# A change to a kernel

A Trainium2 kernel in raw Bass for eight cores. Each change is traced through the code before it is run; then its result is given, and at the end why.

## The inputs

From the reference program:

~~~python
D_MODEL = 1024
BATCH = 8
SEQ = 2048
DEPTH = 4
GRID_W = 64
HEAD_DIM = 64
N_Q_HEADS = 8
N_KV_HEADS = 2
Q_GROUP = N_Q_HEADS // N_KV_HEADS
ATTN_DIM = N_Q_HEADS * HEAD_DIM
KV_DIM = N_KV_HEADS * HEAD_DIM
Q_BLOCK = 128
ROPE_THETA = 10000.0
ROPE_AXIS_DIM = HEAD_DIM // 2
CONV_HEADS = 8
CONV_DIM = CONV_HEADS * HEAD_DIM
IN_DIM = ATTN_DIM + 2 * KV_DIM + 3 * CONV_DIM
MIX_DIM = ATTN_DIM + CONV_DIM
POOL_WINDOWS = (2, 4, 8, 16)
POOL_GROUP = D_MODEL // len(POOL_WINDOWS)
D_FF = 2816
N_EVEN = (DEPTH + 1) // 2
N_ODD = DEPTH // 2
RMS_EPS = 1e-6
kernel_name = "hybrid_attn_shortconv_pool_convffn_encoder"
def setup_inputs(seed: int = 0) -> dict:
    key = jax.random.key(seed)
    ks = jax.random.split(key, 12)
    f32 = jnp.float32
    x = jax.random.normal(ks[0], (BATCH, SEQ, D_MODEL), f32)
    norm_g = 1.0 + 0.05 * jax.random.normal(ks[1], (DEPTH, 4, D_MODEL), f32)
    mix_w_in = jax.random.normal(ks[2], (N_EVEN, D_MODEL, IN_DIM), f32) * D_MODEL ** -0.5
    q_norm_g = 1.0 + 0.05 * jax.random.normal(ks[3], (N_EVEN, HEAD_DIM), f32)
    k_norm_g = 1.0 + 0.05 * jax.random.normal(ks[4], (N_EVEN, HEAD_DIM), f32)
    sconv_w = jax.random.normal(ks[5], (N_EVEN, 3, CONV_DIM), f32) * 3 ** -0.5
    mix_w_out = jax.random.normal(ks[6], (N_EVEN, MIX_DIM, D_MODEL), f32) * MIX_DIM ** -0.5
    pool_w = jax.random.normal(ks[7], (N_ODD, len(POOL_WINDOWS), POOL_GROUP, POOL_GROUP), f32) * POOL_GROUP ** -0.5
    pool_scale = 1.0 + 0.1 * jax.random.normal(ks[8], (N_ODD, D_MODEL), f32)
    ffn_w_up = jax.random.normal(ks[9], (DEPTH, D_MODEL, 2 * D_FF), f32) * D_MODEL ** -0.5
    ffn_conv_w = jax.random.normal(ks[10], (DEPTH, 3, 2 * D_FF), f32) * 3 ** -0.5
    ffn_w_down = jax.random.normal(ks[11], (DEPTH, D_FF, D_MODEL), f32) * D_FF ** -0.5
    return {"x": x, "norm_g": norm_g, "mix_w_in": mix_w_in, "q_norm_g": q_norm_g,
            "k_norm_g": k_norm_g, "sconv_w": sconv_w, "mix_w_out": mix_w_out,
            "pool_w": pool_w, "pool_scale": pool_scale, "ffn_w_up": ffn_w_up,
            "ffn_conv_w": ffn_conv_w, "ffn_w_down": ffn_w_down}
~~~

## The kernel

This version passes the check below. Parts that the changes do not touch are left out, as marked.

~~~python
import itertools
from contextlib import ExitStack
import numpy as np
import concourse.bass as bass
import concourse.mybir as mybir
from concourse.bass_utils import run_bass_kernel_spmd
F32 = mybir.dt.float32
BF16 = mybir.dt.bfloat16
AF = mybir.ActivationFunctionType
ALU = mybir.AluOpType
S = 2048
D = 1024
NCH = 8
DFF = 2816
NFC = 22
DEPTH = 4
# ... lines 17 to 19 left out
SB_END = 229344
GR = 32
PERM64 = np.array([(d + 16) if (d % 32) < 16 else (d - 16) for d in range(64)])
POOL_W = (2, 4, 8, 16)
# ... lines 24 to 27 left out
        self.off = {}
    def add(self, name, ncols):
        self.off[name] = self.n
# ... lines 31 to 47 left out
    for gi in range(4):
# ... lines 49 to 52 left out
PL = make_prm_layout()
def fm(vec, nchunk):
    return np.ascontiguousarray(vec.reshape(nchunk, 128).T)
def pack_prm(norm_g, q_norm_g, k_norm_g, sconv_w, pool_scale, ffn_conv_w):
    prm = np.zeros((128, PL.n), np.float32)
# ... lines 58 to 77 left out
    for o_ in range(2):
        o = PL.off[f"psc{o_}"]
        prm[:, o:o + 8] = fm(pool_scale[o_], 8)
    for gi in range(4):
# ... lines 82 to 113 left out
    for base in (768 + 512, 768 + 1024, 768):
# ... lines 115 to 122 left out
def pack_w_out(w):
    return np.ascontiguousarray(w.reshape(8, 128, 8, 128).transpose(2, 1, 0, 3).reshape(8, 128, 1024))
def pack_w_up(w):
    u = w[:, :DFF].reshape(8, 128, NFC, 128)
    g = w[:, DFF:].reshape(8, 128, NFC, 128)
# ... lines 128 to 134 stand in the diff
    __slots__ = ("ap", "space", "lo", "hi", "p0", "p1")
    def __init__(self, ap, space, lo, hi, p0, p1):
        self.ap, self.space, self.lo, self.hi, self.p0, self.p1 = ap, space, lo, hi, p0, p1
class Buf:
    def __init__(self, t, space, off, ncols, es):
        self.t, self.space, self.off, self.ncols, self.es = t, space, off, ncols, es
    def __call__(self, c0, c1, p0=0, p1=128):
# ... lines 142 to 179 left out
class Prog:
# ... lines 181 to 183 left out
        self.sb_top = SB_BASE
# ... lines 185 to 188 left out
        self.at = {"sb": [[set() for _ in range(nsb)] for _ in range(2)],
                   "ps": [[set() for _ in range(nps)] for _ in range(2)]}
# ... lines 191 to 194 left out
        self.bias = 0
    def alloc(self, ncols, dtype, name=None):
        es = 4 if dtype == F32 else 2
        nbytes = (ncols * es + 31) // 32 * 32
        off = self.sb_top
        self.sb_top += nbytes
        assert self.sb_top <= SB_END, f"SBUF overflow {self.sb_top}"
        self.nbuf += 1
        t = self.nc.alloc_sbuf_tensor_at(f"{name or 'b'}_{self.nbuf}", [128, ncols], dtype, offset=off)
        return Buf(t, "sb", off, ncols, es)
    def alloc_at(self, off, ncols, dtype, name=None):
        es = 4 if dtype == F32 else 2
        self.nbuf += 1
        t = self.nc.alloc_sbuf_tensor_at(f"{name or 'b'}_{self.nbuf}", [128, ncols], dtype, offset=off)
        return Buf(t, "sb", off, ncols, es)
# ... lines 210 to 223 left out
    def add(self, eng, fn, reads=(), writes=(), dma=None, cost=100.0, table=None):
# ... lines 225 to 232 left out
        op.eng = eng
# ... lines 234 to 365 left out
    def emit(self):
        nc = self.nc
        with ExitStack() as st:
# ... lines 369 to 377 left out
            for eng in by_eng:
                seen = {}
                for op in by_eng[eng]:
                    last = {}
                    for p in op.deps:
                        po = self.ops[p]
                        key = ("d", po.dsem) if po.is_dma else ("e", po.eng)
                        at = po.dval if po.is_dma else place[p]
# ... lines 386 to 400 left out
            def run(engname, e):
                for op, last in plan[engname]:
                    need = []
                    for key, (_, p) in last:
                        sem = dsem[key[1]] if key[0] == "d" else esem[key[1]]
                        need.append((sem, self.ops[p].sigval))
# ... lines 407 to 419 left out
            with nc.Block() as block:
                @block.tensor
                def _(e):
                    run("pe", e)
                @block.scalar
                def _(e):
                    run("act", e)
                @block.vector
                def _(e):
                    run("dve", e)
                @block.gpsimd
                def _(e):
                    run("pool", e)
                @block.sync
                def _(e):
# ... lines 435 to 439 left out
    return n
def act_ns(out, ptrs):
    return 110.0 + 90.0 * ptrs + 0.833 * width(out)
def dve_ns(out, psum):
# ... lines 444 to 449 stand in the diff
    def __call__(self, c0, c1, p0=0, p1=128):
        assert 0 <= c0 < c1 <= self.ncols
        return self.parent(self.base + c0, self.base + c1, p0, p1)
class DummyBuf:
    def __call__(self, c0, c1, p0=0, p1=128):
        return View(None, "sb", 0, 0, p0, p1)
class Builder:
    def __init__(self, layers, plan=None):
        self.layers = layers
# ... lines 459 to 462 left out
        P = Prog(nc)
        P.record = plan is None
        self.P = P
        dt = nc.dram_tensor
        self.d_x = dt("xT", [NCH, 128, S], F32, kind="ExternalInput").ap()
        self.d_prm = dt("prm", [128, PL.n], F32, kind="ExternalInput").ap()
        self.d_cos = dt("cosT", [128, S], F32, kind="ExternalInput").ap()
        self.d_sin = dt("sinT", [128, S], F32, kind="ExternalInput").ap()
        self.d_win = dt("w_in", [2, NIN, 128, 1024], F32, kind="ExternalInput").ap()
# ... lines 472 to 478 stand in the diff
        self.xT = P.alloc(NCH * S, F32, "xT")
        self.HW = S + 2
        self.hT = P.alloc(NCH * self.HW, BF16, "hT")
        self.prm = P.alloc(PL.n, F32, "prm")
# ... lines 483 to 506 stand in the diff
    def xt(self, c, t0, t1):
        return self.xT(c * S + t0, c * S + t1)
    def ht(self, c, t0, t1):
        return self.hT(c * self.HW + t0 + 1, c * self.HW + t1 + 1)
# ... lines 511 to 513 left out
    def mm(self, out, lhsT, rhs, start, stop, cost=None):
        self.P.add("pe", lambda e: e.matmul(out.ap, lhsT.ap, rhs.ap, start=start, stop=stop),
                   reads=[lhsT, rhs], writes=[out],
                   cost=max(60.0, 2.5 + width(out) / 2.4) if cost is None else cost)
    def act(self, out, in_, func, bias=None, scale=1.0):
        reads = [in_]
        kw = {}
        if bias is not None:
            reads.append(bias)
            kw["bias"] = bias.ap
        if isinstance(scale, View):
            reads.append(scale)
            kw["scale"] = scale.ap
        else:
            kw["scale"] = float(scale)
        op = self.P.add("act", lambda e: e.activation(out=out.ap, in_=in_.ap, func=func, **kw),
                   reads=reads, writes=[out], cost=act_ns(out, len(reads) - 1), table=TABLE.get(func))
        op.rank = op.idx + self.P.bias + self.act_bias
# ... lines 532 to 535 left out
    def tt(self, eng, out, in0, in1, op):
        self.P.add(eng, lambda e: e.tensor_tensor(out=out.ap, in0=in0.ap, in1=in1.ap, op=op),
                   reads=[in0, in1], writes=[out], cost=self.ew_ns(eng, out, (in0, in1)))
    def stt(self, eng, out, in0, scalar, in1, op0, op1):
        reads = [in0, in1]
        if isinstance(scalar, View):
            reads.append(scalar)
            sc = scalar.ap
        else:
            sc = float(scalar)
        self.P.add(eng, lambda e: e.scalar_tensor_tensor(out=out.ap, in0=in0.ap, scalar=sc, in1=in1.ap, op0=op0, op1=op1),
                   reads=reads, writes=[out], cost=self.ew_ns(eng, out, (in0, in1)) + 40.0)
    def ts(self, eng, out, in0, s1, op0, s2=None, op1=None):
        reads = [in0]
        a1 = s1
        if isinstance(s1, View):
            reads.append(s1)
            a1 = s1.ap
        a2 = s2
        if isinstance(s2, View):
            reads.append(s2)
            a2 = s2.ap
        if op1 is None:
            self.P.add(eng, lambda e: e.tensor_scalar(out=out.ap, in0=in0.ap, scalar1=a1, scalar2=None, op0=op0),
                       reads=reads, writes=[out], cost=self.ew_ns(eng, out, (in0,)))
        else:
            self.P.add(eng, lambda e: e.tensor_scalar(out=out.ap, in0=in0.ap, scalar1=a1, scalar2=a2, op0=op0, op1=op1),
                       reads=reads, writes=[out], cost=self.ew_ns(eng, out, (in0,)))
    def recip(self, out, in_):
        self.P.add("dve", lambda e: e.reciprocal(out=out.ap, in_=in_.ap), reads=[in_], writes=[out], cost=100.0 + 6.37 * width(out))
    def memset(self, eng, out, val):
        self.P.add(eng, lambda e: e.memset(out.ap, val), writes=[out])
    def copy(self, eng, out, in_):
        self.P.add(eng, lambda e: e.tensor_copy(out=out.ap, in_=in_.ap), reads=[in_], writes=[out],
                   cost=self.ew_ns(eng, out, (in_,)))
# ... lines 571 to 573 left out
                   cost=dve_ns(out, False) + 60.0)
    def dma_in(self, queue, out, src_ap, key):
        self.P.add(queue, lambda e: e.dma_start(out=out.ap, in_=src_ap), writes=[out], dma=key,
# ... lines 577 to 592 stand in the diff
    def w_get(self, src_fn, ncols):
        if self.plan is None:
            self.w_reqs.append((src_fn, ncols))
            return self.dummy
        i = self.w_next_get
        self.w_next_get += 1
        assert self.plan[i][1] == ncols
# ... lines 600 to 610 stand in the diff
        while self.w_next_issue < len(self.plan) and self.w_next_issue < self.w_next_get + self.W_AHEAD:
            j = self.w_next_issue
            src_fn, ncols = self.plan[j]
            size = ncols * 2
            lo = self.w_head
            if lo + size > self.WRING_BYTES:
                lo = 0
            hi = lo + size
# ... lines 619 to 623 left out
            buf = self.w_bufcache[key]
            semk = f"w{j % self.W_NSEM}"
            op = self.P.add("pool", (lambda sf, b, n: (lambda e: e.dma_start(out=b(0, n).ap, in_=sf())))(src_fn, buf, ncols),
                            writes=[buf(0, ncols)], dma=semk, cost=ncols * 128 * 2 / 130.0)
            prev = self.w_semlast.get(semk)
# ... lines 629 to 631 left out
            self.w_items[j] = (lo, hi, buf, op)
            self.w_head = hi
            self.w_next_issue += 1
# ... lines 635 to 642 stand in the diff
        self.memset("dve", self.ones(0, 128), 1.0)
        self.memset("dve", self.blk(0, 128), 0.0)
# ... lines 645 to 873 stand in the diff
        def nb():
            turn[0] += 1
            return turn[1][turn[0] % len(turn[1])]
# ... lines 877 to 880 left out
        def win_get(k):
            return self.w_get((lambda e_=e, k_=k: self.d_win[e_, k_]), 1024)
        def proj(bank, wsl, t0, n=512):
# ... lines 884 to 888 left out
        self.P.add("dve", lambda en: en.reduce_max(out=self.cst(2, 3).ap, in_=self.prm(oq, oq + 64).ap,
                                                   axis=mybir.AxisListType.X, apply_absolute_value=True),
                   reads=[self.prm(oq, oq + 64)], writes=[self.cst(2, 3)])
        self.P.add("dve", lambda en: en.reduce_max(out=self.cst(3, 4).ap, in_=self.prm(ok, ok + 64).ap,
                                                   axis=mybir.AxisListType.X, apply_absolute_value=True),
# ... lines 894 to 901 stand in the diff
            self.dma_in("sp", ct(0, 512), self.d_cos[:, t0:t0 + 512], "cos0")
            self.dma_in("sp", stb(0, 512), self.d_sin[:, t0:t0 + 512], "sin0")
        def rope(wsl, tt, gname, j):
# ... lines 905 to 918 stand in the diff
            self.tt("pool", t1(0, 512), t1(0, 512), t2(0, 512), ALU.add)
            if j is not None:
                self.tt("dve", qT(j * S + t0, j * S + t0 + 512), t1(0, 512), r(0, 512), ALU.mult)
# ... lines 922 to 926 left out
        def values(wv, tk):
            b = nb()
            for kc in range(NCH):
                self.mm(self.bank(b, 0, 128), self.ht(kc, tk * 128, tk * 128 + 128),
                        wv(kc * 128, kc * 128 + 128), kc == 0, kc == NCH - 1)
# ... lines 932 to 943 stand in the diff
            wgb = win_get(13 + c)
            for tt in range(4):
# ... lines 946 to 952 stand in the diff
            for tt in range(4):
# ... lines 954 to 965 stand in the diff
            for d in range(NCH):
                wsl = self.w_get((lambda e_=e, d_=d: self.d_wout[e_, d_]), 1024)
                b = ybanks[d % len(ybanks)]
# ... lines 969 to 976 stand in the diff
                    self.copy("dve", evv, self.bank(b))
                    self.tt("pool", sq(0, 512), evv, evv, ALU.mult)
                else:
                    self.act(sq(0, 512), self.bank(b), AF.Square)
                    self.act(evv, self.bank(b), AF.Copy, scale=gv)
                if pend is not None:
                    self.mm(self.bank(sbank), self.ones(0, 128), pend(0, 512), d == 1, False)
                    yield
# ... lines 985 to 991 stand in the diff
                if shadow:
                    self.stt("dve", evv, evv, self.pc(f"g{li}_1", d), r(0, 512), ALU.mult, ALU.mult)
                    self.tt("dve", xv, xv, evv, ALU.add)
                else:
# ... lines 996 to 1002 stand in the diff
                else:
# ... lines 1004 to 1029 stand in the diff
            yield from queries(2)
            have[0] = 2
            yield from conv(2)
# ... lines 1033 to 1035 left out
        def outs():
            while landed[0] < 1:
                yield
            yield from outproj(0, (6,), 7, True, evs[0])
        landed = [0]
        fill = itertools.chain(rest(), outs())
# ... lines 1042 to 1053 stand in the diff
            g = j // 2
            sb0 = (i % 2) * 2
            for hh in range(2):
                p0, p1 = hh * 64, hh * 64 + 64
# ... lines 1058 to 1060 left out
            pt = ptbig[i % 3]
# ... lines 1062 to 1064 left out
        def pv_step(i):
            j, qt, kc = steps[i]
            g = j // 2
            pt = ptbig[i % 3]
# ... lines 1069 to 1079 left out
        for i in range(len(steps) + 1):
            if i < len(steps):
                j, qt, kc = steps[i]
# ... lines 1083 to 1092 left out
            if i >= 1:
                P.bias = -4000
                pv_step(i - 1)
# ... lines 1096 to 1104 stand in the diff
def get_builder(layers):
    key = tuple(layers)
    if key not in _CACHE:
# ... lines 1108 to 1144 left out
~~~

## The check

Each version is built for the chip and then run in the instruction-level simulator with its race detector on. The run must end, and the outputs must be finite and agree with the reference within bounds. A version can fail by a data race, a semaphore race, a deadlock, NaN or inf, wrong values, a read of memory that it has not written, or a refusal by the build. The simulator fills memory that was never written with NaN and refuses most reads of bytes that still belong to an earlier tile.

## Change 1, to the kernel above

~~~diff
--- before.py
+++ after.py
@@ -128,7 +128,7 @@
     ug = np.stack([u, g], axis=3)
     return np.ascontiguousarray(ug.transpose(2, 1, 0, 3, 4).reshape(NFC, 128, 2048))
 def pack_w_dn(w):
-    return np.ascontiguousarray(w.reshape(NFC, 128, 1024))
+    return np.ascontiguousarray(w.reshape(2, 11, 128, 8, 128).transpose(3, 0, 2, 1, 4).reshape(16, 128, 1408))
 def pack_w_pool(w):
     return np.ascontiguousarray(w.reshape(4, 2, 128, 256).transpose(0, 2, 1, 3).reshape(4, 128, 512))
 class View:
@@ -444,6 +444,7 @@
     return (200.0 if psum else 160.0) + 1.042 * width(out)
 def pool_ns(out):
     return 120.0 + 2.33 * width(out)
+WMAX = 688
 class Sub:
     def __init__(self, parent, base, ncols):
         self.parent, self.base, self.ncols = parent, base, ncols
@@ -472,7 +473,7 @@
         self.d_wout = dt("w_out", [2, 8, 128, 1024], F32, kind="ExternalInput").ap()
         self.d_wpool = dt("w_pool", [2, 4, 128, 512], F32, kind="ExternalInput").ap()
         self.d_wup = dt("w_up", [DEPTH, NFC, 128, 2048], F32, kind="ExternalInput").ap()
-        self.d_wdn = dt("w_dn", [DEPTH, NFC, 128, 1024], F32, kind="ExternalInput").ap()
+        self.d_wdn = dt("w_dn", [DEPTH, 16, 128, 1408], F32, kind="ExternalInput").ap()
         self.d_y = dt("yT", [NCH, 128, S], F32, kind="ExternalOutput").ap()
         pst = nc.alloc_psum_tensor("ps", [128, 4096], F32)
         self.ps = Buf(pst, "ps", 0, 4096, 4)
@@ -483,24 +484,50 @@
         self.ones = P.alloc(128, BF16, "ones")
         self.blk = P.alloc(128, BF16, "blk")
         self.cst = P.alloc(8, F32, "cst")
-        self.sqbig = P.alloc(8 * 512, BF16, "sqb")
-        self.sqb = [Sub(self.sqbig, k * 512, 512) for k in range(8)]
-        self.sqi = 0
-        self.tmp = [P.alloc(512, F32, "tmp") for _ in range(8)]
+        self.pgt = P.alloc(8, F32, "pgt")
+        self.psw = P.alloc(8, F32, "psw")
+        self.hsave = P.alloc(64, F32, "hsave")
         self.w_init()
-        self.tmi = 0
-        self.phase_base = P.sb_top
+        o = P.sb_top
+        self.sq_off = o
+        o += 8192
+        self.tmp_off = o
+        o += 4 * 4 * WMAX + 2 * 4 * WMAX
+        self.act_off = o
+        o += 30720
+        self.ev_off = o
+        o += 8 * 4 * WMAX
+        self.mix_off = o
+        assert o + 8192 <= SB_END, o
+        self.sqr = [P.alloc_at(self.sq_off + k * 2 * WMAX, WMAX, BF16, "sq") for k in range(4)]
+        self.ugr = [P.alloc_at(self.tmp_off + k * 4 * WMAX, WMAX, F32, "ug") for k in range(4)]
+        self.nrr = [P.alloc_at(self.tmp_off + (4 + k) * 4 * WMAX, WMAX, F32, "nr") for k in range(2)]
+        self.evs = [P.alloc_at(self.ev_off + k * 4 * WMAX, WMAX, F32, "ev") for k in range(8)]
+        self.actb = P.alloc_at(self.act_off, NFC * WMAX, BF16, "act")
+        self.turn = {}
         self.uid = 0
         self.act_bias = 0
+        self.store_out = False
+        self.out_ops = []
+        self.side = None
+        self.light = False
+        self.ev_free = NCH
         self.build()
+    def nxt(self, name, of):
+        k = self.turn.get(name, -1) + 1
+        self.turn[name] = k
+        return of[k % len(of)]
+    def unit(self, u, h, off=0):
+        ap = self.ps.t[0:128, u * 1024:(u + 1) * 1024].rearrange("p (a c) -> p a c", a=2)[:, :, off:off + h]
+        return View(ap, "ps", u * 4096, u * 4096 + 4096, 0, 128)
+    def two(self, v):
+        return View(v.ap.rearrange("p (a c) -> p a c", a=2), v.space, v.lo, v.hi, v.p0, v.p1)
+    def pair(self, u, n, buf):
+        if n <= 512:
+            return self.bank(2 * u, 0, n), buf(0, n)
+        return self.unit(u, n // 2), self.two(buf(0, n))
     def bank(self, b, c0=0, c1=512, p0=0, p1=128):
         return self.ps(b * 512 + c0, b * 512 + c1, p0, p1)
-    def nsq(self):
-        self.sqi = (self.sqi + 1) % len(self.sqb)
-        return self.sqb[self.sqi]
-    def ntmp(self):
-        self.tmi = (self.tmi + 1) % len(self.tmp)
-        return self.tmp[self.tmi]
     def pc(self, name, c=0):
         o = PL.off[name] + c
         return self.prm(o, o + 1)
@@ -577,16 +604,15 @@
                    cost=width(out) * 128 * 4 / 180.0)
     def dma_out(self, queue, dst_ap, in_, key):
         return self.P.add(queue, lambda e: e.dma_start(out=dst_ap, in_=in_.ap), reads=[in_], dma=key, cost=width(in_) * 128 * 4 / 180.0)
-    WRING_BYTES = 18432
-    W_AHEAD = 6
-    W_NSEM = 8
+    WRING_BYTES = 17920
+    W_AHEAD = 10
+    W_NSEM = 12
     def w_init(self):
         self.wbase = self.P.alloc(self.WRING_BYTES // 2, BF16, "wring")
         self.w_reqs = []
         self.w_next_get = 0
         self.w_next_issue = 0
         self.w_head = 0
-        self.w_dead = 0
         self.w_items = {}
         self.w_bufcache = {}
         self.w_semlast = {}
@@ -600,11 +626,10 @@
         self.w_fill()
         assert i in self.w_items, "weight ring too small for live set"
         return self.w_items[i][2]
-    def w_release(self):
+    def w_release(self, buf):
         if self.plan is None:
             return
-        self.w_dead = self.w_next_get
-        for k in [k for k in self.w_items if k < self.w_dead]:
+        for k in [k for k in self.w_items if k < self.w_next_get and self.w_items[k][2] is buf]:
             del self.w_items[k]
         self.w_fill()
     def w_fill(self):
@@ -635,8 +660,6 @@
     def build(self):
         P = self.P
         self.dma_in("sp", self.prm(0, PL.n), self.d_prm, "prm")
-        self.store_out = False
-        self.out_ops = []
         for tt in range(4):
             for c in range(NCH):
                 self.dma_in("sp", self.xt(c, tt * 512, tt * 512 + 512), self.d_x[c][:, tt * 512:tt * 512 + 512], f"x{tt}_{c}")
@@ -645,229 +668,261 @@
         self.memset("dve", self.blk(0, 64, 0, 64), 1.0)
         self.memset("dve", self.blk(64, 128, 64, 128), 1.0)
         self.memset("dve", self.cst(0, 1), EPS)
+        for c in range(NCH):
+            self.memset("pool", self.hT(c * self.HW, c * self.HW + 1), 0.0)
+            self.memset("pool", self.hT(c * self.HW + S + 1, c * self.HW + S + 2), 0.0)
         for li in self.layers:
-            P.sb_top = self.phase_base
             if li % 2 == 0:
                 self.attn_mixer(li)
             else:
-                self.pool_mixer(li)
-            P.sb_top = self.phase_base
+                self.pool_setup(li)
             self.ffn(li)
+        self.drain()
         fin = P.add("sp", None)
         fin.deps = [o.idx for o in self.out_ops]
         if self.plan is not None:
             P.emit()
-    def x_rstd(self, t0, n, statbank, out=None):
+    def pull(self, k):
+        while k > 0 and self.side is not None:
+            k -= 1
+            if next(self.side, 0) == 0:
+                self.side = None
+    def drain(self):
+        while self.side is not None:
+            self.pull(64)
+    def stat_mm(self, u, sq, n, first, last):
+        if n <= 512:
+            self.mm(self.bank(2 * u, 0, n), self.ones(0, 128), sq(0, n), first, last)
+            return
+        h = n // 2
+        for a in range(2):
+            self.mm(self.bank(2 * u + a, 0, h), self.ones(0, 128), sq(a * h, a * h + h), first, last)
+    def rstd(self, u, n, out):
+        pv, t = self.pair(u, n, self.nxt("nr", self.nrr))
+        self.act(t, pv, AF.Ln, bias=self.cst(0, 1), scale=1.0 / D)
+        self.act(out, View(t.ap if n <= 512 else t.ap.rearrange("p a c -> p (a c)"), t.space, t.lo, t.hi, 0, 128), AF.Exp, scale=-0.5)
+    def x_stat(self, u, x0, n):
         for c in range(NCH):
-            sq = self.nsq()
-            xv = self.xt(c, t0, t0 + n)
-            self.act(sq(0, n), xv, AF.Square)
-            self.mm(self.bank(statbank, 0, n), self.ones(0, 128), sq(0, n), c == 0, c == NCH - 1)
-        return self.rsqrt_bank(statbank, n, 1.0 / D, out=out)
-    def rsqrt_bank(self, statbank, n, scale, out=None):
-        ln = self.ntmp()
-        self.act(ln(0, n), self.bank(statbank, 0, n), AF.Ln, bias=self.cst(0, 1), scale=scale)
-        if out is not None:
-            self.act(out, ln(0, n), AF.Exp, scale=-0.5)
-            return None
-        r = self.ntmp()
-        self.act(r(0, n), ln(0, n), AF.Exp, scale=-0.5)
-        return r
-    def prenorm_pads(self):
+            sq = self.nxt("sq", self.sqr)
+            self.act(sq(0, n), self.xt(c, x0, x0 + n), AF.Square)
+            self.stat_mm(u, sq, n, c == 0, c == NCH - 1)
+            yield 1
+    def prenorm(self, gname, x0, n, u=3):
+        yield from self.x_stat(u, x0, n)
+        r = self.nxt("nr", self.nrr)
+        self.rstd(u, n, r(0, n))
+        yield 1
         for c in range(NCH):
-            self.memset("pool", self.hT(c * self.HW, c * self.HW + 1), 0.0)
-            self.memset("pool", self.hT(c * self.HW + S + 1, c * self.HW + S + 2), 0.0)
-    def prenorm_tile(self, gname, tt):
-        t0 = tt * 512
-        r = self.x_rstd(t0, 512, 6 + (tt % 2))
-        for c in range(NCH):
-            self.stt("dve", self.ht(c, t0, t0 + 512), self.xt(c, t0, t0 + 512),
-                     self.pc(gname, c), r(0, 512), ALU.mult, ALU.mult)
-    def prenorm_to_hT(self, gname):
-        self.prenorm_pads()
-        for tt in range(4):
-            self.prenorm_tile(gname, tt)
-    def post_evac(self, ybank, n, d, gname, scale=None, on_act=False, comb=None):
-        evv = self.ev[d](0, n)
-        sq = self.nsq()
-        if scale is None:
-            self.act(sq(0, n), self.bank(ybank, 0, n), AF.Square)
-            if on_act:
-                self.act(evv, self.bank(ybank, 0, n), AF.Copy, scale=self.pc(gname, d))
-            else:
-                self.ts("dve", evv, self.bank(ybank, 0, n), self.pc(gname, d), ALU.mult)
-        else:
-            self.act(sq(0, n), self.bank(ybank, 0, n), AF.Square, scale=scale)
-            if on_act:
-                self.act(evv, self.bank(ybank, 0, n), AF.Copy, scale=comb)
-            else:
-                self.ts("dve", evv, self.bank(ybank, 0, n), self.pc(gname, d), ALU.mult, scale, ALU.mult)
-        return sq
-    def post_apply(self, statbank, t0, n):
-        r = self.rsqrt_bank(statbank, n, 1.0 / D)
+            self.stt("dve", self.ht(c, x0, x0 + n), self.xt(c, x0, x0 + n), self.pc(gname, c), r(0, n), ALU.mult, ALU.mult)
+            yield 1
+    def evac(self, u, d, n, su, gain, scale=None, last=None):
+        sq = self.nxt("sq", self.sqr)
+        pv, sv = self.pair(u, n, sq)
+        self.act(sv, pv, AF.Square, scale=1.0 if scale is None else scale)
+        pv, ev = self.pair(u, n, self.evs[d])
+        self.act(ev, pv, AF.Copy, scale=gain)
+        self.stat_mm(su, sq, n, d == 0, d == NCH - 1)
+    def post(self, su, x0, n, store=False):
+        r = self.nxt("nr", self.nrr)
+        self.rstd(su, n, r(0, n))
+        yield 1
+        self.ev_free = 0
         for d in range(NCH):
-            evv = self.ev[d](0, n)
-            self.tt("dve", evv, evv, r(0, n), ALU.mult)
-            xv = self.xt(d, t0, t0 + n)
-            self.tt("dve", xv, xv, evv, ALU.add)
-            if self.store_out:
-                self.out_ops.append(self.dma_out("sp", self.d_y[d][:, t0:t0 + n], xv, f"y{t0}_{d}"))
-    def pool_mixer(self, li):
+            ev = self.evs[d](0, n)
+            xv = self.xt(d, x0, x0 + n)
+            self.tt("dve", ev, ev, r(0, n), ALU.mult)
+            yield 1
+            self.tt("dve" if store and d % 2 else "pool", xv, xv, ev, ALU.add)
+            self.ev_free = d + 1
+            yield 1
+            if store:
+                self.out_ops.append(self.dma_out("sp", self.d_y[d][:, x0:x0 + n], xv, f"y{x0}_{d}"))
+    def pool_setup(self, li):
+        o = li // 2
+        po_, go_ = PL.off[f"psc{o}"], PL.off[f"g{li}_1"]
+        for gi in range(4):
+            self.ts("dve", self.psw(2 * gi, 2 * gi + 2), self.prm(po_ + 2 * gi, po_ + 2 * gi + 2), 1.0 / POOL_W[gi], ALU.mult)
+        self.tt("dve", self.pgt(0, 8), self.psw(0, 8), self.prm(go_, go_ + 8), ALU.mult)
+    OB = (0, 680, 1364, 2048)
+    def pool_part(self, li, k, b0, b1):
         P = self.P
         o = li // 2
-        PADW = 8
-        W = S + 2 * PADW
-        self.ev = [P.alloc(512, F32, "ev") for _ in range(8)]
-        hf = [P.alloc(W, F32, "hf") for _ in range(2)]
-        sa = [P.alloc(W, F32, "sa")]
-        sb = [P.alloc(W, F32, "sb")]
-        rfull = P.alloc(S, F32, "rfull")
-        pgt = P.alloc(8, F32, "pgt")
-        po_, go_ = PL.off[f"psc{o}"], PL.off[f"g{li}_1"]
-        self.tt("dve", pgt(0, 8), self.prm(po_, po_ + 8), self.prm(go_, go_ + 8), ALU.mult)
-        for b in hf:
-            self.memset("pool", b(0, PADW), 0.0)
-            self.memset("pool", b(PADW + S, W), 0.0)
-        for tt in range(4):
-            self.x_rstd(tt * 512, 512, 6 + (tt % 2), out=rfull(tt * 512, tt * 512 + 512))
+        n = b1 - b0
+        o0, o1 = self.OB[k], self.OB[k + 1]
+        m = o1 - o0
+        WB = 704
+        off = self.mix_off
+        rb = P.alloc_at(off, 32 + WMAX, F32, "rb")
+        hb = [P.alloc_at(off + 2880 + q * 8 * WB, WB, F32, "hb") for q in range(2)]
+        sm = [P.alloc_at(off + 2880 + q * 8 * WB + 4 * WB, WB, F32, "sm") for q in range(2)]
+        assert off + 2880 + 16 * WB <= SB_END, off + 2880 + 16 * WB - SB_END
+        if k > 0:
+            q = self.pool_n
+            self.copy("dve", rb(0, 32), rb(q, q + 32))
+        self.pool_n = n
+        yield from self.x_stat(3, b0, n)
+        self.rstd(3, n, rb(32, 32 + n))
+        yield 1
         for c in range(NCH):
             gi = c // 2
             w = POOL_W[gi]
-            h = hf[c % 2]
-            A = sa[0]
-            B = sb[0]
-            for hh in range(2):
-                t0 = hh * 1024
-                self.stt("dve", h(PADW + t0, PADW + t0 + 1024), self.xt(c, t0, t0 + 1024), self.pc(f"g{li}_0", c),
-                         rfull(t0, t0 + 1024), ALU.mult, ALU.mult)
-            def lvl(dst, src, lo, hi, s0, s1, eng):
-                half = (lo + hi) // 2
-                for (a, b_) in ((lo, half), (half, hi)):
-                    self.tt(eng, dst(a + PADW, b_ + PADW), src(a + s0 + PADW, b_ + s0 + PADW),
-                            src(a + s1 + PADW, b_ + s1 + PADW), ALU.add)
-            lvl(A, h, -7, S + 7, -1, 0, "dve")
-            cur = A
-            if w >= 4:
-                lvl(B, A, -6, S + 6, -1, 1, "dve")
-                cur = B
-            if w >= 8:
-                lvl(A, B, -4, S + 4, -2, 2, "dve")
-                cur = A
-            if w >= 16:
-                lvl(B, A, 0, S, -4, 4, "dve")
-                cur = B
-            nl = w // 2
-            ol = PL.off[f"pfl{gi}"]
-            self.tt("dve", cur(PADW, PADW + nl), cur(PADW, PADW + nl), self.prm(ol, ol + nl), ALU.mult)
+            h, A = hb[c % 2], sm[c % 2]
+            t1 = min(o1 + 8, b1)
+            def at(buf, a, b):
+                return buf(a - o0 + 8, b - o0 + 8)
+            if k == 0:
+                self.memset("pool", h(0, 8), 0.0)
+            else:
+                self.copy("pool", h(0, 8), self.hsave(c * 8, c * 8 + 8))
+            if k == 2:
+                self.memset("pool", h(8 + m, 16 + m), 0.0)
+            self.stt("dve", at(h, o0, t1), self.xt(c, o0, t1), self.pc(f"g{li}_0", c),
+                     rb(o0 - b0 + 32, t1 - b0 + 32), ALU.mult, ALU.mult)
+            yield 1
+            if k < 2:
+                self.copy("pool", self.hsave(c * 8, c * 8 + 8), at(h, o1 - 8, o1))
+            eng = "dve" if c % 2 else "pool"
+            ext = {2: (0,), 4: (1, 0), 8: (3, 2, 0), 16: (7, 6, 4, 0)}[w]
+            move = 0
+            for lv, e in enumerate(ext):
+                lo, hi = o0 - e, o1 + e
+                if lv == 0:
+                    self.tt(eng, at(A, lo, hi), at(h, lo - 1, hi - 1), at(h, lo, hi), ALU.add)
+                    self.act(at(h, o0, o1), at(h, o0, o1), AF.Copy, scale=float(w))
+                else:
+                    d = 1 << (lv - 1)
+                    self.tt(eng, at(A, lo - move - d, hi - move - d), at(A, lo - move - d, hi - move - d),
+                            at(A, lo - move + d, hi - move + d), ALU.add)
+                    move += d
+                yield 1
+            if k == 0:
+                nl = w // 2
+                ol = PL.off[f"pfl{gi}"]
+                self.tt("dve", at(A, -move, nl - move), at(A, -move, nl - move), self.prm(ol, ol + nl), ALU.mult)
             nr = w // 2 - 1
-            if nr > 0:
+            if k == 2 and nr > 0:
                 orr = PL.off[f"pfr{gi}"]
-                self.tt("dve", cur(PADW + S - nr, PADW + S), cur(PADW + S - nr, PADW + S), self.prm(orr, orr + nr), ALU.mult)
-            for hh in range(2):
-                t0 = hh * 1024
-                self.stt("dve", self.ht(c, t0, t0 + 1024), cur(PADW + t0, PADW + t0 + 1024), 1.0 / w,
-                         h(PADW + t0, PADW + t0 + 1024), ALU.mult, ALU.subtract)
-        yb = 0
-        wp = [self.w_get((lambda o_=o, g_=gi: self.d_wpool[o_, g_]), 512) for gi in range(4)]
-        for tt in range(4):
-            t0 = tt * 512
-            sb_ = 6 + (tt % 2)
-            pend = None
-            for d in range(NCH):
-                gi, dd = d // 2, d % 2
-                b = yb % 6
-                yb += 1
-                for cc in range(2):
-                    self.mm(self.bank(b), wp[gi](cc * 256 + dd * 128, cc * 256 + dd * 128 + 128),
-                            self.ht(2 * gi + cc, t0, t0 + 512), cc == 0, cc == 1)
-                sq = self.post_evac(b, 512, d, f"g{li}_1", scale=self.pc(f"psc{o}", d), on_act=True, comb=pgt(d, d + 1))
-                if pend is not None:
-                    self.mm(self.bank(sb_), self.ones(0, 128), pend[0](0, 512), pend[1] == 0, False)
-                pend = (sq, d)
-            self.mm(self.bank(sb_), self.ones(0, 128), pend[0](0, 512), False, True)
-            self.post_apply(sb_, t0, 512)
-        self.w_release()
-        self.prenorm_to_hT(f"g{li}_2")
+                self.tt("dve", at(A, S - nr - move, S - move), at(A, S - nr - move, S - move), self.prm(orr, orr + nr), ALU.mult)
+            self.tt("pool", self.ht(c, o0, o1), at(A, o0 - move, o1 - move), at(h, o0, o1), ALU.subtract)
+            yield 1
+        hm = m // 2
+        for gi in range(4):
+            wp = self.w_get((lambda o_=o, g_=gi: self.d_wpool[o_, g_]), 512)
+            for dd in range(2):
+                d = 2 * gi + dd
+                u = self.nxt("unit", self.ring)
+                for a in range(2):
+                    for cc in range(2):
+                        self.mm(self.bank(2 * u + a, 0, hm), wp(cc * 256 + dd * 128, cc * 256 + dd * 128 + 128),
+                                self.ht(2 * gi + cc, o0 + a * hm, o0 + a * hm + hm), cc == 0, cc == 1)
+                self.evac(u, d, m, 3, self.pgt(d, d + 1), scale=self.psw(d, d + 1))
+                yield 1
+            self.w_release(wp)
+        yield from self.post(3, o0, m)
+        yield from self.prenorm(f"g{li}_2", o0, m)
     def ffn(self, li):
-        P = self.P
-        self.store_out = (li == self.layers[-1])
-        self.ev = [P.alloc(512, F32, "ev") for _ in range(8)]
-        actb = P.alloc(NFC * 1024, BF16, "act")
         fo = PL.off[f"fcw{li}"]
+        odd = li % 2 == 1
+        cuts = (0, 688, 1372, 2048)
+        heads = (0, 686, 1370, 2048)
+        last = li == self.layers[-1]
         def cw(tap, ch):
             return self.prm(fo + tap * 44 + ch, fo + tap * 44 + ch + 1)
-        tiles = [(0, 342), (342, 342), (684, 340)]
-        pair = 0
-        pend_tail = [None]
-        for hf in range(2):
-            base = hf * 1024
+        def after(k):
+            x0, n = cuts[k], cuts[k + 1] - cuts[k]
+            yield from self.post(2, x0, n, store=last)
+            if last:
+                return
+            if odd:
+                yield from self.prenorm(f"g{li + 1}_0", heads[k], heads[k + 1] - heads[k])
+            else:
+                yield from self.pool_part(li + 1, k, cuts[k], cuts[k + 1])
+        for k in range(3):
+            x0, n = cuts[k], cuts[k + 1] - cuts[k]
+            h = n // 2
+            self.ring = (0, 1, 2)
+            late = None
             for c in range(NFC):
                 wsl = self.w_get((lambda l_=li, c_=c: self.d_wup[l_, c_]), 2048)
-                for (st_, n) in tiles:
-                    t0 = base + st_
-                    bu = (pair % 3) * 2
-                    bg = bu + 1
-                    pair += 1
-                    for kc in range(NCH):
-                        self.mm(self.bank(bu, 0, n + 2), wsl(kc * 256, kc * 256 + 128), self.ht(kc, t0 - 1, t0 + n + 1),
-                                kc == 0, kc == NCH - 1)
-                    for kc in range(NCH):
-                        self.mm(self.bank(bg, 0, n + 2), wsl(kc * 256 + 128, kc * 256 + 256), self.ht(kc, t0 - 1, t0 + n + 1),
-                                kc == 0, kc == NCH - 1)
-                    tu = self.ntmp()
-                    tg = self.ntmp()
-                    gl = self.ntmp()
-                    self.act(tu(0, n), self.bank(bu, 1, n + 1), AF.Copy, scale=cw(1, c))
-                    self.act(tg(0, n), self.bank(bg, 1, n + 1), AF.Copy, scale=cw(1, NFC + c))
-                    self.stt("dve", tu(0, n), self.bank(bu, 0, n), cw(0, c), tu(0, n), ALU.mult, ALU.add)
-                    self.stt("dve", tg(0, n), self.bank(bg, 0, n), cw(0, NFC + c), tg(0, n), ALU.mult, ALU.add)
-                    self.stt("dve", tu(0, n), self.bank(bu, 2, n + 2), cw(2, c), tu(0, n), ALU.mult, ALU.add)
-                    self.stt("dve", tg(0, n), self.bank(bg, 2, n + 2), cw(2, NFC + c), tg(0, n), ALU.mult, ALU.add)
-                    if pend_tail[0] is not None:
-                        pend_tail[0]()
-                    def tail(gl=gl, tg=tg, tu=tu, n=n, c=c, st_=st_):
-                        self.act(gl(0, n), tg(0, n), AF.Gelu_apprx_tanh)
-                        self.tt("pool", actb(c * 1024 + st_, c * 1024 + st_ + n), gl(0, n), tu(0, n), ALU.mult)
-                    pend_tail[0] = tail
-                self.w_release()
-            if pend_tail[0] is not None:
-                pend_tail[0]()
-                pend_tail[0] = None
-            for t2 in range(2):
-                a0 = t2 * 512
-                t0 = base + a0
-                for c in range(NFC):
-                    wsl = self.w_get((lambda l_=li, c_=c: self.d_wdn[l_, c_]), 1024)
-                    for d in range(NCH):
-                        self.mm(self.bank(d), wsl(d * 128, d * 128 + 128), actb(c * 1024 + a0, c * 1024 + a0 + 512),
-                                c == 0, c == NFC - 1)
-                    self.w_release()
-                prev = None
-                first = True
-                for d in (7, 0, 1, 2, 3, 4, 5, 6):
-                    sq = self.post_evac(d, 512, d, f"g{li}_3")
-                    if prev is not None:
-                        self.mm(self.bank(7), self.ones(0, 128), prev(0, 512), first, False)
-                        first = False
-                    prev = sq
-                self.mm(self.bank(7), self.ones(0, 128), prev(0, 512), False, True)
-                self.post_apply(7, t0, 512)
+                got = []
+                for ug in range(2):
+                    u = self.nxt("unit", self.ring)
+                    for a in range(2):
+                        t0 = x0 + a * h
+                        for kc in range(NCH):
+                            self.mm(self.bank(2 * u + a, 0, h + 2), wsl(kc * 256 + ug * 128, kc * 256 + ug * 128 + 128),
+                                    self.ht(kc, t0 - 1, t0 + h + 1), kc == 0, kc == NCH - 1)
+                    t = self.nxt("ug", self.ugr)
+                    t2 = self.two(t(0, n))
+                    ch = c + ug * NFC
+                    self.act(t2, self.unit(u, h, 1), AF.Copy, scale=cw(1, ch))
+                    self.stt("dve", t2, self.unit(u, h, 0), cw(0, ch), t2, ALU.mult, ALU.add)
+                    self.stt("dve", t2, self.unit(u, h, 2), cw(2, ch), t2, ALU.mult, ALU.add)
+                    got.append(t)
+                    self.pull(1 if self.light else 2)
+                self.w_release(wsl)
+                if late is not None:
+                    late()
+                def late(tu=got[0], tg=got[1], c=c):
+                    self.act(tg(0, n), tg(0, n), AF.Gelu_apprx_tanh)
+                    self.tt("pool", self.actb(c * n, c * n + n), tg(0, n), tu(0, n), ALU.mult)
+            late()
+            for d in range(NCH):
+                u = d % 2
+                self.ring = (1 - u,)
+                for q in range(2):
+                    wsl = self.w_get((lambda l_=li, i_=2 * d + q: self.d_wdn[l_, i_]), 1408)
+                    for c in range(11):
+                        cc = q * 11 + c
+                        for a in range(2):
+                            self.mm(self.bank(2 * u + a, 0, h), wsl(c * 128, c * 128 + 128),
+                                    self.actb(cc * n + a * h, cc * n + a * h + h), cc == 0, cc == NFC - 1)
+                    self.w_release(wsl)
+                    self.pull(4)
+                while self.side is not None and self.ev_free <= d:
+                    self.pull(1)
+                self.evac(u, d, n, 2, self.pc(f"g{li}_3", d))
+            self.drain()
+            self.side = after(k)
+            self.ev_free = 0
+            self.pull(1)
+            self.light = odd
     def attn_mixer(self, li):
         P = self.P
         e = li // 2
-        self.prenorm_to_hT(f"g{li}_0")
-        qT = P.alloc(4 * S, BF16, "qT")
-        kT = P.alloc(2 * S, BF16, "kT")
+        A = self.act_off
+        qT = P.alloc_at(A, 4 * S, BF16, "qT")
+        kT = P.alloc_at(A + 16384, 2 * S, BF16, "kT")
+        ct = P.alloc_at(A + 24576, 512, F32, "cos")
+        stb = P.alloc_at(A + 26624, 512, F32, "sin")
+        convT = P.alloc_at(self.ev_off, 4 * S, BF16, "convT")
+        z = P.alloc_at(self.ev_off + 16384, S + 2, F32, "z")
         VW = 16 * 2 * 128
-        vaug = P.alloc(VW, BF16, "vaug")
-        convT = P.alloc(4 * S, BF16, "convT")
-        late = P.sb_top
-        z = P.alloc(S + 2, F32, "z")
-        ct = P.alloc(512, F32, "cos")
-        stb = P.alloc(512, F32, "sin")
-        P.sb_top = late
-        evs = [[P.alloc(512, F32, "ev") for _ in range(8)], [P.alloc_at(kT.off + k * 2048, 512, F32, "ev") for k in range(8)]]
+        V = self.ev_off + 24608
+        vaug = P.alloc_at(V, VW, BF16, "vaug")
+        assert V + 10240 <= SB_END and A + 30720 <= self.ev_off
+        offs = [A + 24576, A + 26624, A + 28672] + [self.ev_off + 16384 + 2048 * k for k in range(4)] + [V + 8192]
+        ev0 = [P.alloc_at(v, 512, F32, "ev") for v in offs]
+        offs = [A + 16384 + 2048 * k for k in range(4)] + [V + 2048 * k for k in range(4)]
+        ev1 = [P.alloc_at(v, 512, F32, "ev") for v in offs]
+        evs = [ev0, ev1]
+        small = [P.alloc_at(self.tmp_off + 2048 * k, 512, F32, "tmp") for k in range(8)]
+        num, den = small[0], small[1]
+        ptbig = [P.alloc_at(self.sq_off + 2048 * k, 1024, BF16, "pt") for k in range(3)]
+        sq2 = [P.alloc_at(self.sq_off + 6144 + 1024 * k, 512, BF16, "sq") for k in range(2)]
         so = PL.off[f"scw{e}"]
+        early = small[:5] + [ev0[2], ev0[7]]
+        tmps = [early]
+        def ntmp():
+            return self.nxt("tmp", tmps[0])
+        def nsq():
+            return self.nxt("sq2", sq2)
+        def rsq(bank, scale):
+            ln = ntmp()
+            self.act(ln(0, 512), self.bank(bank), AF.Ln, bias=self.cst(0, 1), scale=scale)
+            r = ntmp()
+            self.act(r(0, 512), ln(0, 512), AF.Exp, scale=-0.5)
+            return r
         fill_banks = (6, 7)
         lead_banks = (0, 1, 2, 3, 4, 5)
         turn = [0, lead_banks]
@@ -894,8 +949,6 @@
                    reads=[self.prm(ok, ok + 64)], writes=[self.cst(3, 4)])
         self.tt("dve", self.cst(1, 2), self.cst(2, 3), self.cst(3, 4), ALU.mult)
         self.ts("dve", self.cst(1, 2), self.cst(1, 2), -8.0, ALU.mult)
-        self.memset("pool", z(0, 1), 0.0)
-        self.memset("pool", z(S + 1, S + 2), 0.0)
         self.memset("pool", vaug(0, VW), 1.0)
         def tables(tt):
             t0 = tt * 512
@@ -905,14 +958,14 @@
             t0 = tt * 512
             b1, b3 = nb(), nb()
             yield from proj(b1, wsl, t0)
-            sq = self.nsq()
+            sq = nsq()
             self.act(sq(0, 512), self.bank(b1), AF.Square)
-            t1 = self.ntmp()
-            t2 = self.ntmp()
+            t1 = ntmp()
+            t2 = ntmp()
             self.ts("dve", t1(0, 512), self.bank(b1), self.pc(gname), ALU.mult)
             self.mm(self.bank(b3), self.blk(0, 128), sq(0, 512), True, True)
             yield
-            r = self.rsqrt_bank(b3, 512, 1.0 / 64)
+            r = rsq(b3, 1.0 / 64)
             self.shuffle(t2(0, 512), t1(0, 512))
             self.tt("dve", t1(0, 512), t1(0, 512), ct(0, 512), ALU.mult)
             self.tt("pool", t2(0, 512), t2(0, 512), stb(0, 512), ALU.mult)
@@ -932,12 +985,13 @@
             for g in range(2):
                 o = (tk * 2 + g) * 128
                 self.act(vaug(o, o + 64), self.bank(b, g * 64, g * 64 + 64), AF.Copy)
-        def queries(tt):
-            tables(tt)
+        def queries(tt, load=True):
+            if load:
+                tables(tt)
             for j in range(4):
                 wm = win_get(j)
                 yield from rope(wm, tt, f"gq{e}", j)
-                self.w_release()
+                self.w_release(wm)
         def conv(c):
             wgc = win_get(5 + c)
             wci = win_get(9 + c)
@@ -946,7 +1000,7 @@
                 t0 = tt * 512
                 b1, b2 = nb(), nb()
                 yield from proj(b1, wgc, t0)
-                g = self.ntmp()
+                g = ntmp()
                 self.copy("dve", g(0, 512), self.bank(b1))
                 yield from proj(b2, wci, t0)
                 self.tt("dve", z(1 + t0, 1 + t0 + 512), self.bank(b2), g(0, 512), ALU.mult)
@@ -954,12 +1008,13 @@
                 t0 = tt * 512
                 b3 = nb()
                 yield from proj(b3, wgb, t0)
-                t = self.ntmp()
+                t = ntmp()
                 self.ts("dve", t(0, 512), z(1 + t0, 1 + t0 + 512), self.prm(so + 4 + c, so + 4 + c + 1), ALU.mult)
                 self.stt("dve", t(0, 512), z(t0, t0 + 512), self.prm(so + c, so + c + 1), t(0, 512), ALU.mult, ALU.add)
                 self.stt("dve", t(0, 512), z(t0 + 2, t0 + 514), self.prm(so + 8 + c, so + 8 + c + 1), t(0, 512), ALU.mult, ALU.add)
                 self.tt("dve", convT(c * S + t0, c * S + t0 + 512), self.bank(b3), t(0, 512), ALU.mult)
-            self.w_release()
+            for w in (wgc, wci, wgb):
+                self.w_release(w)
         def outproj(tt, ybanks, sbank, shadow, ev):
             t0 = tt * 512
             pend = None
@@ -969,8 +1024,8 @@
                 for kc in range(NCH):
                     self.mm(self.bank(b), wsl(kc * 128, kc * 128 + 128), mixT(kc, t0, t0 + 512), kc == 0, kc == NCH - 1)
                     yield
-                self.w_release()
-                sq = self.nsq()
+                self.w_release(wsl)
+                sq = nsq()
                 evv = ev[d](0, 512)
                 gv = self.pc(f"g{li}_1", d)
                 if shadow:
@@ -985,7 +1040,7 @@
                 pend = sq
             self.mm(self.bank(sbank), self.ones(0, 128), pend(0, 512), False, True)
             yield
-            r = self.rsqrt_bank(sbank, 512, 1.0 / D)
+            r = rsq(sbank, 1.0 / D)
             for d in range(NCH):
                 evv = ev[d](0, 512)
                 xv = self.xt(d, t0, t0 + 512)
@@ -996,7 +1051,7 @@
                     self.tt("dve", evv, evv, r(0, 512), ALU.mult)
                     self.tt("pool", xv, xv, evv, ALU.add)
             for c in range(NCH):
-                sq = self.nsq()
+                sq = nsq()
                 xv = self.xt(c, t0, t0 + 512)
                 if shadow:
                     self.tt("pool", sq(0, 512), xv, xv, ALU.mult)
@@ -1004,26 +1059,38 @@
                     self.act(sq(0, 512), xv, AF.Square)
                 self.mm(self.bank(sbank), self.ones(0, 128), sq(0, 512), c == 0, c == NCH - 1)
                 yield
-            r = self.rsqrt_bank(sbank, 512, 1.0 / D)
+            r = rsq(sbank, 1.0 / D)
             for c in range(NCH):
                 self.stt("dve", self.ht(c, t0, t0 + 512), self.xt(c, t0, t0 + 512),
                          self.pc(f"g{li}_2", c), r(0, 512), ALU.mult, ALU.mult)
         def drain(it):
             for _ in it:
                 pass
-        wk = win_get(4)
-        wv = win_get(17)
         for tt in range(4):
+            if li == self.layers[0]:
+                drain(self.prenorm(f"g{li}_0", tt * 512, 512, u=3))
+            elif tt == 2:
+                self.drain()
+            if tt == 2:
+                tmps[0] = small[2:]
+                self.memset("pool", z(0, 1), 0.0)
+                self.memset("pool", z(S + 1, S + 2), 0.0)
+            wk = win_get(4)
+            wv = win_get(17)
             tables(tt)
-            drain(rope(wk, tt, f"gk{e}", None))
+            for _ in rope(wk, tt, f"gk{e}", None):
+                self.pull(1)
             for tk in range(tt * 4, tt * 4 + 4):
                 values(wv, tk)
-        self.w_release()
-        drain(queries(0))
+                self.pull(2)
+            self.w_release(wk)
+            self.w_release(wv)
+            if tt < 2:
+                for _ in queries(tt, False):
+                    self.pull(1)
         turn[1] = fill_banks
         have = [0]
         def rest():
-            yield from queries(1)
             have[0] = 1
             yield from conv(0)
             yield from conv(1)
@@ -1042,12 +1109,6 @@
         steps = [(j, qt, kc) for qt in range(4) for j in range(4) for kc in range(16)]
         RATE = 2.75
         credit = [0.0]
-        ptbig = [Sub(self.sqbig, k * 1024, 1024) for k in range(3)]
-        self.sqb = [Sub(self.sqbig, k * 512, 512) for k in range(6, 8)]
-        num = P.alloc_at(self.tmp[0].off, 512, F32, "num")
-        den = P.alloc_at(self.tmp[1].off, 512, F32, "den")
-        tmps = self.tmp
-        self.tmp = tmps[2:]
         self.act_bias = -8000
         def qk_step(i):
             j, qt, kc = steps[i]
@@ -1096,9 +1157,6 @@
                 P.bias = 0
         drain(fill)
         self.act_bias = 0
-        self.tmp = tmps
-        self.sqb = [Sub(self.sqbig, k * 512, 512) for k in range(8)]
-        self.prenorm_pads()
         for tt in range(1, 4):
             drain(outproj(tt, (0, 1, 2, 3, 4), 5 + tt % 3, False, evs[tt % 2]))
 _CACHE = {}
~~~

### Trace

1. Diff in order.
 - `pack_w_dn` and `d_wdn` become 16 slabs of 128x1408 per layer.
 - `WMAX = 688` is new. Fixed regions sq/tmp/act/ev/mix replace the phase allocations, and `pgt`, `psw`, `hsave` are new small buffers.
 - `unit`, `two`, `pair` address two PSUM banks at once.
 - The weight ring is 17920 bytes, with 10 ahead, 12 semaphores and release by buffer.
 - `build` moves the hT pads to the start, calls `pool_setup(li)` for odd layers and ends with `drain`.
 - Prenorm, post and pool become generators pulled from `self.side`.
 - `ffn` runs three cuts of 688, 684 and 676 columns. The attention buffers move into the fixed regions.

2. `pack_w_dn`. DFF splits as (2, 11, 128) and columns as (8, 128); the transpose gives (d, q, p, c, col), so slab 2d+q holds chunks q*11+c. `ffn` reads `i_=2 * d + q` with `cc = q * 11 + c` and `wsl(c * 128, ...)`. For d=0, q=1, c=10 this is cc=21, the last chunk. It agrees.

3. Space. Known bytes: xT 65536, hT 32800, ones/blk/cst/pgt/psw/hsave 864, ring 17920, sq 8192, tmp 16512, act 30720, ev 22016, and the pool's mix use 2880+11264=14144. The sum is 208704 against 229344. `SB_BASE` and the full length of `prm` are left out, so the total cannot be formed, and no finding rests on it. Inside the regions, `actb` takes 22*688*2=30272 of 30720, and `vaug` plus its extra tile ends at ev_off+34848, below the pool's ev_off+36160.

4. PSUM units. Unit u is banks 2u and 2u+1. Each up-projection matmul writes h+2=346 columns at most, inside one bank. Does the next cut's ring (0,1,2) clobber the post statistics in unit 2? `self.pull(1)` after `self.side = after(k)` runs `rstd(2...)` up to its first yield, so that read is recorded before the next cut's writes. ACT and DVE may read several banks in one instruction, by the Trainium skill's advanced engine details. This closes.

5. hT sharing. Side k=0 writes hT 0..680 while cut 1 reads from 687; side k=1 writes 680..1364 while cut 2 reads from 1371. Side k=2 writes 1364..2048 while the next layer's cut 0 reads up to 688. For odd layers the heads 0..686 and 686..1370 also stay below those reads. Disjoint.

6. Can the main evacuation overwrite `evs` that the side still needs? An even side takes 17 yields (post), 9 (statistics and rstd), 36 (eight windows), 8 (evac), 17 (post), 17 (prenorm). The second post ends at yield 87. The initial pull plus 22*2*2=88 gives 89, so `evs` is free before the first down evac. It closes by two yields.

7. Window sums. For w=16, ext is (7,6,4,0): A covers o0-7..o1+7, then shifts by 1, 2 and 4 leave move=7, and the last write starts at index 1. The top index is m+15=699 of 704. The in-place add writes where `in0` starts and reads `in1` 2d ahead, an ascending pattern. `h` is scaled by w after its level-0 read and after `hsave` is taken. At k=1, `rb(0,32)` takes the previous `rb(688,720)`, which is x columns 656..688, and o0-b0+32=24 selects column 680. The arithmetic holds, provided 1/w is supplied through `psw`.

8. Weight ring. A pool slab of 1024 bytes is held over about two pulls beside a 4096-byte up slab; the live set stays far below 17920. The item after it need not overlap it. The part of `w_fill` that tests overlap is left out.

9. Attention aliases. While the side still runs at tt=0 and 1, `early` uses tmp bytes 0..10240, while `nrr` starts at 11008. `sq2` starts at 6144 while `sqr` ends at 5504. The `z` pads wait for `self.drain()` at tt=2, so `evs` is not overwritten under the side. This closes too.

10. Who writes `psw` and `pgt` before their first read? The only printed writer is `pool_setup`: `self.ts("dve", self.psw(2 * gi, 2 * gi + 2), ...)` and `self.tt("dve", self.pgt(0, 8), ...)`. The only printed caller is the `else: self.pool_setup(li)` of the layer loop, reached for li=1 after `self.ffn(0)` has returned.

11. The reader: in `ffn(0)`, odd is False and last is False when layer 1 is included, so `after(0)` yields from `self.pool_part(li + 1, k, cuts[k], cuts[k + 1])`, which is pool_part(1, 0). By step 6 its evacs are yields 63 to 70, pulled during cut 1's up loop of layer 0. There it calls `self.evac(u, d, m, 3, self.pgt(d, d + 1), scale=self.psw(d, d + 1))`. These become `AF.Square` with the `psw` pointer scale and `AF.Copy` with the `pgt` pointer scale. Nothing has been recorded as writing either buffer.

12. Could the scheduler place the DVE writes first? `add` receives the ACT reads earlier than the `ts` and `tt` writes, so the writes are later accesses of the same bytes; dependence in program order keeps them behind those reads. Could an earlier tile have filled those bytes? `alloc` advances `sb_top` past them, and every `alloc_at` region starts above them, so no alias writes them. They hold only the fill value. Pool_part(1,1) also runs before setup, since `self.drain()` at cut 2 finishes it inside `ffn(0)`. A third use in layer 3 would find layer 1's values instead of its own, but that comes later.

13. Ranking. The read of `psw` and `pgt` in layer 0's second cut is certain on every schedule and precedes any value comparison. The unwritten bytes are NaN, so an NaN report would be the same event seen one step on. The other places traced close, with the space total unformed. The forecast is a refused or flagged read of never-written scale columns in the first pool evac.

Verdict before the run: it reads memory that it has not written, or goes out of bounds (chance of passing: 4 in 100).

### Result

The version read memory that it had not written, or went out of bounds.

~~~text
RuntimeError: Attempt to read data for sbuf tensor rb_101_143 (id: 106) accessed memory that's potentially conflicting with
  - rb_85_127 (line 208, 
~~~

## Trying a fix

The message, cut off after "(line 208,", refuses a read through `rb_101_143` of bytes still held by `rb_85_127`. Both are the carried rstd row: every `pool_part` call runs the added `rb = P.alloc_at(off, 32 + WMAX, F32, "rb")`, a new tensor on the same bytes. For k > 0 its first use is `self.copy("dve", rb(0, 32), rb(q, q + 32))`. At k=1, q is 688, and those columns were written only through the k=0 tensor. Step 7 checked this arithmetic, not the tensor's identity. The repair must keep one `rb` over the calls; `hb` and `sm` are written before each read, and `hsave` is already persistent. Steps 10 to 12 name a separate fault: layer 0's side reads `psw` and `pgt` before `pool_setup(1)`. The setup must precede the even layer's `ffn`.

~~~diff
--- before.py
+++ after.py
@@ -505,4 +505,5 @@
         self.evs = [P.alloc_at(self.ev_off + k * 4 * WMAX, WMAX, F32, "ev") for k in range(8)]
         self.actb = P.alloc_at(self.act_off, NFC * WMAX, BF16, "act")
+        self.rb = P.alloc_at(self.mix_off, 32 + WMAX, F32, "rb")
         self.turn = {}
         self.uid = 0
@@ -675,6 +676,5 @@
             if li % 2 == 0:
                 self.attn_mixer(li)
-            else:
-                self.pool_setup(li)
+                self.pool_setup(li + 1)
             self.ffn(li)
         self.drain()
@@ -753,5 +753,5 @@
         WB = 704
         off = self.mix_off
-        rb = P.alloc_at(off, 32 + WMAX, F32, "rb")
+        rb = self.rb
         hb = [P.alloc_at(off + 2880 + q * 8 * WB, WB, F32, "hb") for q in range(2)]
         sm = [P.alloc_at(off + 2880 + q * 8 * WB + 4 * WB, WB, F32, "sm") for q in range(2)]
~~~

One tensor now writes and reads the carried columns, and its 2880 bytes end where `hb` begins. Layer 2's `vaug` may overwrite them, but layer 3's k=0 writes columns 32 to 720 before reading any. `pool_setup(3)` is recorded after layer 1's pool side was drained, so its overwrite harms no reader. No space is added. The remaining risk is a fault in the window sums, the weight ring or the attention aliases that the early stop hid. Chance of passing: 80 in 100.

The patched version passed the check.

The pass confirms that one `rb` handle clears the refusal. That hunk leaves the emitted accesses the same; moving `pool_setup` cures a real read before its write. No run tested either hunk alone, nor was the patched version run on a chip. Nothing is given up. "written only through the k=0 tensor" is false: columns 688 to 720 lie inside `vaug`, which layer 0's attention wrote earlier.

## Why change 1 failed

The rule comes from the check: most reads of bytes that still belong to an earlier tile are refused. Before the change, `rfull` was allocated, filled and read within one `pool_mixer` call, so nothing crossed handles.

For the `rb` read only the checker objects: the address is the same and no printed write intervenes between the two parts. A chip would likely read the intended values there (not run).

The trace in hindsight. The forecast named a memory-read failure but by a wrong cause: steps 10 to 13 blame `psw` and `pgt`, while the refused read is of `rb`.

Step 6 is false in its margin, "It closes by two yields": the two `self.pull(4)` calls before the first down `evac` bring the 89 pulls to 97, against 87 needed. Its conclusion stands.

Step 7 is false: "`rb(0,32)` takes the previous `rb(688,720)`". The columns are right, but the read goes through a new `rb` that has written none of them.

Step 13 is false: "a refused or flagged read of never-written scale columns". The run stopped on another buffer.

The fault in steps 10 to 12 does stand in the printed code. The patched version lacks it, since `self.pool_setup(li + 1)` runs before `self.ffn(li)`. Neither run shows its effect by itself.

Steps 3 and 8 rest partly on left-out lines.

To carry over. Where a generator carries data from one call to the next through a buffer that it allocates anew at a fixed address, check that the read uses the handle that wrote the bytes, besides checking columns and addresses.
